# A change to a kernel

A Trainium2 kernel in raw Bass. Each change is traced through the code before it is run; then its result is given, and at the end why.

## The inputs

From the reference program:

~~~python
D_MODEL = 1024
BATCH = 1
SEQ = 256
DEPTH = 2
HEAD_DIM = 64
N_A_LAYERS = DEPTH // 2
N_B_LAYERS = DEPTH - N_A_LAYERS
DIFF_HEADS = D_MODEL // (2 * HEAD_DIM)
DIL_GROUPS = ((128, 1), (512, 4), (2048, 16))
N_GROUPS = len(DIL_GROUPS)
DIL_HEADS = D_MODEL // HEAD_DIM
D_FF = 4 * D_MODEL
ROPE_THETA = 10000.0
BLOCK = 128
LAM_STD = 0.1
EPS = 1e-6
MEM_LEN = 256
CONV_WIDTH = 256
CONV_K = 3
RET_HEADS = 4
RET_QK_DIM = 64
RET_V_DIM = 128
RET_CHUNK = 128
RET_QK = RET_HEADS * RET_QK_DIM
RET_V = RET_HEADS * RET_V_DIM
ROPE_BASE = 10000.0
SG_GROUPS = 4
SG_GROUP_DIM = 64
SG_WIDTH = SG_GROUPS * SG_GROUP_DIM
SG_CHUNK = 128
N_BRANCH = 3
XA_HEADS = 4
XA_HEAD_DIM = D_MODEL // XA_HEADS
D_FF_2 = -(-8 * D_MODEL // (3 * 256)) * 256
IN_WIDTHS = (CONV_WIDTH, CONV_WIDTH, CONV_WIDTH,
             RET_QK, RET_QK, RET_V, RET_V,
             2 * SG_WIDTH,
             N_BRANCH * D_MODEL)
IN_COLS = int(sum(IN_WIDTHS))
_drawn_inputs = setup_inputs
def setup_inputs(seed=0):
    out = dict(first_inputs(seed))
    for name, value in second_inputs(seed + 1).items():
        if name != "x":
            out[name + "_2"] = value
    return out
def setup_inputs(seed=0):
    import zlib
    import numpy as np
    out = dict(_drawn_inputs(seed))
    spreads = {}
    factors = {'a_k_gain': 3.268,
     'a_lam_q1': 8.0,
     'a_sub_gain': 2.84,
     'kv_norm': 8.0,
     'kv_k_gain': 8.0,
     'b_norm': 8.0,
     'b_q_gain': 8.0,
     'norm_mix_2': 3.604,
     'ret_gn_2': 8.0,
     'sg_ln_2': 8.0,
     'norm_xa_2': 8.0,
     'norm_mem_2': 8.0,
     'norm_ffn_2': 5.353,
     'final_norm_2': 2.854}
    for name, (base, spread) in spreads.items():
        noise = np.random.default_rng([zlib.crc32(name.encode()), seed]).standard_normal(out[name].shape)
        drawn = base * np.exp(spread * noise) if base else spread * noise
        out[name] = __import__('jax').numpy.asarray(drawn.astype(out[name].dtype))
    for name, factor in factors.items():
        out[name] = (out[name] * factor).astype(out[name].dtype)
    return out
~~~

## The kernel

This version passes the check below. Parts that the changes do not touch are left out, as marked.

~~~python
import math
from contextlib import ExitStack
import numpy as np
import concourse.bass as bass
from concourse import mybir
from concourse.alu_op_type import AluOpType as ALU
ACT = mybir.ActivationFunctionType
F32, F32R, BF16, I32 = mybir.dt.float32, mybir.dt.float32r, mybir.dt.bfloat16, mybir.dt.int32
X = mybir.AxisListType.X
P = 128
EPS = 1e-6
RAW, SPLIT = 3, 3
# ... lines 13 to 28 left out
    def mark(self, name, key=None, by=1):
        s = self.sem(name)
        self.count[name] += by
        if key is not None:
            assert key not in self.seen, key
            self.seen[key] = (name, self.count[name])
        return s, by
    def at(self, *key):
        if self.known is None:
            self.asked.add(key)
            return self.sem("unknown"), 1
        name, value = self.known[key]
        return self.sem(name), value
# ... lines 42 to 61 left out
def build(nc, a, a_c, out, known):
    S, D = a["x"].shape[1:]
    T = S // P
    KD = D // P
# ... lines 66 to 70 left out
    with ctx:
        M = Marks(nc, ctx, known)
        mark, at = M.mark, M.at
# ... lines 74 to 84 left out
        hT = [(sb(f"hT{i}_hi", [P, KD, S], F32R), sb(f"hT{i}_lo", [P, KD, S], F32R)) for i in range(2)]
# ... lines 86 to 94 left out
        rst = sb("rst", [P, 8])
# ... lines 96 to 100 left out
        WORK = 14208
        work, work_r = sb_twice("work", [P, WORK])
# ... lines 103 to 112 left out
        ps = ctx.enter_context(nc.psum_tensor("ps", [P, 8, 512], F32))
# ... lines 114 to 135 left out
        def unit_weights(u):
            kind, g, i = u
# ... lines 138 to 160 left out
        MB = len(tiles)
        for half in range(2):
# ... lines 163 to 194 left out
        qkT = [take(4, S) for _ in range(2)]
        vbuf = [take(T, 512) for _ in range(2)]
        pr = take(2, 384)
        prT = [take(2, 384) for _ in range(2)]
        grows = vbuf[0][:, 0, 0:256].rearrange("p (t c) -> p t c", t=2)
        up_s, up_q = qk_raw
# ... lines 201 to 206 stand in the diff
        b_o = nat[:, 0, :].rearrange("p (k s) -> p k s", k=4)
# ... lines 208 to 215 stand in the diff
        gbc = heads_in[:, 0:2 + 2 * G3]
        lamv = heads_in[:, 2 + 2 * G3:]
        mst, dst = take(T, 16), take(T, 16)
# ... lines 219 to 225 left out
        kmT = take(KD, S)
# ... lines 227 to 235 left out
        on = kmf[:, 0:T * 512].rearrange("p (t c) -> p t c", t=T)
# ... lines 237 to 239 left out
        q_hi, q_lo = [pn_r[:, KD * S * j:KD * S * (j + 1)].rearrange("p (k s) -> p k s", k=KD) for j in range(2)]
        k_hi = wide_r[:, 0:KD * S].rearrange("p (k s) -> p k s", k=KD)
# ... lines 242 to 265 left out
        def gcol(name, k):
            return gT[:, grow[name] + k:grow[name] + k + 1]
# ... lines 268 to 291 left out
        turned_at = {}
        B_PRODUCTS, B_MEM, B_OUT = 36, 44, 48
# ... lines 294 to 297 left out
        B_MEM_TURNS = {61: 0, 70: 1}
        last_turn = {}
        def bank_of(u):
            own = u - turned_at["b x"] - T if "b x" in turned_at else -1
            return DN[own][0] if 0 <= own < T else TB + u % 2
# ... lines 303 to 312 left out
        def _(sp):
            for dst_ap, src, key in ((grows[0:N1, 0, :], a["rows"][0:N1], None), (grows[0:N2, 1, :], a["rows"][N1:N1 + N2], None),
                                     (ident[:], a_c["c_ident"], ("constants",))):
                sp.dma_start(dst_ap, src).then_inc(*mark("constants_loaded", key, 16))
            for m, (kc, cols, srcs) in enumerate(tiles):
                slot = m % RAW
                if m >= RAW:
                    sp.wait_ge(*at("lo", m - RAW))
                view = raw[:, slot, :].rearrange("p (k n) -> p k n", k=kc)
                if m < 2:
                    for t in range(T):
                        last = sp.dma_start(x[:, t, m * 512:(m + 1) * 512], a["x"][0, t * P:(t + 1) * P, m * 512:(m + 1) * 512])
                        last.then_inc(*mark(f"x_loaded{m}", ("xload", m) if t == T - 1 else None, 16))
                if m == 0:
                    src = srcs[0][0]
                    sp.dma_start(view[:, 0:2], src[:, 0:2]).then_inc(*mark("first_half_landed", ("landed half",), 16))
                    sp.dma_start(view[:, 2:4], src[:, 2:4]).then_inc(*mark(f"tile_landed{slot}", ("landed", 0), 16))
                    continue
                for n, (src, c0, w) in enumerate(srcs):
                    sp.dma_start(view[:, :, c0:c0 + w], src).then_inc(
                        *mark(f"tile_landed{slot}", ("landed", m) if n == len(srcs) - 1 else None, 16))
                if m == 2:
                    for dst_ap, src, key in (
                            (cs[:], a_c["c_cs"], None), (csp, a_c["c_cs_split"], None), (heads_in, a["heads"].partition_broadcast(P), None),
                            (wide[:, 0:384 + 2 * 512], a_c["c_mask"], ("constants 2",))):
                        sp.dma_start(dst_ap, src).then_inc(*mark("constants2_loaded", key, 16))
                if m == RAW + 1:
                    sp.wait_ge(*at("masks"))
                    sp.dma_start(memr, a["mem_2"][0].rearrange("(t p) d -> p t d", p=P)).then_inc(
# ... lines 342 to 349 stand in the diff
                    sp.wait_ge(*at("final", t, n))
                    sp.dma_start(out[0, t * P:(t + 1) * P, cols], fin[:, t, cols]).then_inc(*mark("stored", ("stored", t, n), 16))
            sp.wait_ge(*at("stored", T - 1, 1))
        @block.tensor
        def _(pe):
            c = Walk()
            def transposes(srcs):
                u = c.tu
                if u >= 2 and bank_of(u) >= TB and bank_of(u) < SC:
                    pe.wait_ge(*at("T free", u - 2))
                for j, s in enumerate(srcs):
                    n = s.shape[0]
                    ins = pe.transpose(ps[0:s.shape[1], bank_of(u), j * P:j * P + n], s, ident[0:n, 0:n])
# ... lines 363 to 367 left out
            def turn(src, nk, ready):
                for g in range(nk // 2):
                    for key in ready(g):
                        pe.wait_ge(*at(*key))
                    transposes([src[:, t, k * P:(k + 1) * P] for k in (2 * g, 2 * g + 1) for t in range(T)])
            def tile(h, k0, banks, start, stop, turned=None, free=None, mid=None, early=None, by_block=False, event="T free"):
                m = c.m
                kc, cols, _ = tiles[m]
                hi, lo = h
                if m not in PARTS:
                    pe.wait_ge(*at("lo", m))
                n = min(512, cols)
                halves = range(cols // n)
                for outer in range(T) if by_block else halves:
                    for inner in halves if by_block else range(T):
# ... lines 383 to 385 left out
                        for k in range(kc):
                            if turned is not None and t == half == 0 and k % 2 == 0:
                                pe.wait_ge(*at(event, turned + (k0 + k) // 2))
                            if m in PARTS and t == 0 and k % (kc // PARTS[m]) == 0:
                                pe.wait_ge(*at(*part("lo", m, k * PARTS[m] // kc)))
# ... lines 391 to 535 left out
            def b_hook(hook):
                half, step, p, turned = b_steps(hook)
                if p is not None:
                    b_av(half, p)
                if step is not None:
                    b_scores(half, step)
                if turned is not None:
# ... lines 543 to 552 stand in the diff
                for k0 in (0, 4):
                    m = c.m
                    pe.wait_ge(*at("lo", m))
                    for nb in range(4):
                        if k0 == 0 and nb % 2 == 0:
                            pe.wait_ge(*at("acc free", ch - 1, nb // 2))
                        for k in range(4):
                            if turned is not None and nb == 0 and k % 2 == 0:
                                pe.wait_ge(*at("T free", turned + (k0 + k) // 2))
                            w = k * 512 + nb * P
                            acc = ps[:, ACC + nb // 2, (nb % 2) * S:(nb % 2 + 1) * S]
                            wh, wl = whi[:, m % SPLIT, w:w + P], wlo[:, m % SPLIT, w:w + P]
                            xh, xl = hi[:, k0 + k, :], lo[:, k0 + k, :]
                            pe.matmul(acc, wh, xh, start=k0 == k == nb % 2 == 0, stop=False)
                            pe.matmul(acc, wh, xl, start=False, stop=False)
                            ins = pe.matmul(acc, wl, xh, start=False, stop=k0 == 4 and k == 3 and nb % 2 == 1)
                        if nb % 2:
                            ins.then_inc(*mark("products", ("acc", m, nb // 2, 0)))
                        if early is not None and k0 == 0 and nb == 1:
                            early()
                        if mid is not None and nb == 1:
                            mid(n + k0 // 4)
                    c.m += 1
                    if k0 == 4:
                        c.ch += 1
                    if slot is not None:
                        slot(n + k0 // 4)
            def mlp(v):
                G = FF // 512
                up_chunk(tx[v], lambda: x_half(v, 1))
                for j in range(1, G + 1):
                    if j < G:
                        up_chunk()
                    for i in range(2):
                        last = j == G and i == 1
                        pe.wait_ge(*at("up lo", v, j - 1, i))
# ... lines 589 to 603 left out
            for n in range(2):
                if n == 0:
                    for half in range(2):
                        for g in range(2):
                            pe.wait_ge(*at("T free", turned_at["mem", half] + g))
# ... lines 609 to 626 left out
            for n in range(B_PRODUCTS):
                ch = c.ch
                half, kind, g = b_chunk(n)
                free = (lambda t, half_: ("acc free", ch - 1, t)) if n % 2 == 0 else None
                def in_tile():
                    if n == 0:
                        x_half(2, 1)
                    b_hook(2 * n)
                tile(hT[0] if kind == "q" else hT[1], 4 * (n % 2), ACCB, n % 2 == 0, n % 2 == 1,
                     tx[2] if n < 4 else None, free, None, in_tile, event="b in" if n < 2 else "T free")
                c.ch += n % 2
                if n == 1:
# ... lines 639 to 641 left out
                    for t in range(T):
                        for r in range(4):
                            q0 = 64 * (r % 2) + 32 * t
                            ins = pe.matmul(ps[q0:q0 + 32, OB + 1, r // 2:r // 2 + 1], by_residue[:, r, :], st[:, t:t + 1], start=True, stop=True)
# ... lines 646 to 652 stand in the diff
                tile(hT[0], 4 * (n % 2), ACCB, n % 2 == 0, n % 2 == 1, None, free, None, lambda: b_hook(2 * n))
                c.ch += n % 2
                b_hook(2 * n + 1)
            ch = c.ch
            pe.wait_ge(*at("b o split"))
# ... lines 658 to 668 left out
            for l in range(L2):
# ... lines 670 to 749 left out
                def xa_scores(h):
                    pe.wait_ge(*at("q split", l, h))
                    if h >= 2:
                        pe.wait_ge(*at("xexp", l, h - 2))
                    elif h == 0:
                        pe.wait_ge(*at("keys split", l))
# ... lines 756 to 768 left out
                def xa_values(h):
                    pe.wait_ge(*at("T free", up_[h]))
                    if h >= 2:
                        pe.wait_ge(*at("xo lo", l, h - 2))
                    elif h == 0:
                        pe.wait_ge(*at("values split", l))
# ... lines 775 to 802 left out
                for h in range(2):
                    pe.wait_ge(*at("xo lo", l, h))
# ... lines 805 to 810 left out
                for h in (2, 3):
                    pe.wait_ge(*at("xo lo", l, h))
# ... lines 813 to 831 left out
        def _(act):
            c = Walk()
            sc = nc.scalar
            CP = ACT.Copy
            def split(m):
# ... lines 837 to 840 left out
                    act.wait_ge(*at("acc", m - SPLIT, T - 1, tiles[m - SPLIT][1] // 1024))
                sc.activation(whi[:, m % SPLIT, :], raw[:, m % RAW, :], CP).then_inc(*mark("hi_ready", ("hi", m)))
            def split_part(m, j):
                act.wait_ge(*at(*part_landed(m, j)))
                cols = part_of(m, j)
                sc.activation(whi[:, m, cols], raw[:, m, cols], CP).then_inc(*mark("hi_ready", part("hi", m, j)))
# ... lines 847 to 849 left out
            def hi_of(dst, gain=None, n=512, by_place=False):
                u = c.tu
                act.wait_ge(*at("T", u))
                b = ps[:, bank_of(u), 0:n]
                if gain is None:
                    ins = sc.activation(dst, b, CP)
                else:
                    for j in range(2):
                        d, s = dst[:, j * S:(j + 1) * S], b[:, j * S:(j + 1) * S]
                        if by_place:
                            d, s = by_position(d), by_token(s)
                        ins = sc.activation(d, s, CP, scale=gain(j))
                ins.then_inc(*mark("hi_turned", ("T hi", u)))
                c.tu += 1
            def turn(nk, dst, gain=None, first=0, by_place=False):
                for g in range(nk // 2):
                    d = dst[0][:, first + 2 * g:first + 2 * g + 2, :].rearrange("p k s -> p (k s)")
                    hi_of(d, None if gain is None else (lambda j: gain(2 * g + j)), 512, by_place)
# ... lines 868 to 870 left out
            def kv_hi(n):
                for k in range(4 * n, 4 * n + 4):
                    u = turned_at["b x"] + k // 2
                    act.wait_ge(*at("b in", u))
                    ins = sc.activation(by_position(hT[1][0][:, k, :]), by_token(ps[:, bank_of(u), k % 2 * S:(k % 2 + 1) * S]), CP,
                                        scale=gcol("kv", k))
                    if k % 2:
                        ins.then_inc(*mark("hi_turned", ("kv hi", u)))
            def plain(dst, n=512):
# ... lines 880 to 884 left out
                sc.activation(dst, b, CP).then_inc(*mark("turned_a", ("T free", u)))
# ... lines 886 to 888 left out
            def stats(v, junk):
                for t in range(T):
# ... lines 891 to 894 left out
                    sc.activation(junk, x[:, t, :], ACT.Square, accum_out=st[:, t:t + 1]).then_inc(
# ... lines 896 to 902 left out
            def out_of_acc(fn, dst, rs=None, n=512, ts=range(T)):
# ... lines 904 to 906 left out
                for t in ts:
                    act.wait_ge(*at("acc", m, t, 0))
                    scale = 1.0 if rs is None else rs[0][:, t:t + 1]
# ... lines 910 to 932 left out
            def b_out(half, p):
                u = c.tu = turned_at["b o", half, p]
                act.wait_ge(*at("T", u))
                src = by_position(ps[:, TB + u % 2, 0:S])
                if half:
                    sc.activation(by_token(hT[1][0][:, 4 + p, :]), src, CP).then_inc(*mark("hi_turned", ("T hi", u)))
                else:
                    sc.activation(by_token(b_o[:, p, :]), src, CP).then_inc(*mark("turned_a", ("T free", u)))
            def b_hook(hook):
                half, step, p, turned = b_steps(hook)
                if p is not None:
                    b_out(half, p)
                if turned is not None:
                    c.tu = turned_at["b p", half, turned]
                    for h in range(1 if half else 2):
                        plain(b_pT[turned % 2][:, h, :])
                if step is not None:
                    b_exps(half, step)
                if hook in B_TURNS:
                    h_, g, s = B_TURNS[hook]
                    c.tu = turned_at["b", h_, g, s]
                    if h_:
                        act.wait_ge(*at("b scores", 0, 7))
# ... lines 956 to 964 stand in the diff
                    if kind == "v":
                        if half and g == 0:
                            act.wait_ge(*at("b av", 0, 3))
                        out_of_acc(CP, lambda tt: b_v[g][:, tt, :], (rsp, ("rsp",)))
# ... lines 969 to 971 left out
                    i, s = NA + G3 * half + g, int(kind == "k")
                    out_of_acc(CP, lambda tt: qk_raw[s][:, tt, :])
                    for tt in range(T):
                        act.wait_ge(*at("acc free", c.ch - 1, tt))
                        act.wait_ge(*(at("sq read", i, 0) if s else at("sq read", i - 1, 1)))
                        sc.activation(sq[:, tt, :], qk_raw[s][:, tt, :], ACT.Square).then_inc(
                            *mark("squares", ("sq", i, s, tt)))
                elif n < B_PRODUCTS + 4:
                    k = (n - B_PRODUCTS) // 2
                    if k:
                        act.wait_ge(*at("sq read", NU - 1, 1))
                    for b in range(2):
                        act.wait_ge(*at("acc", MB + n, b, 0))
                        sc.activation(k2s[k][:, b, :], ps[:, ACC + b, :], CP).then_inc(*mark("acc_out_a", ("acc free", c.ch, b)))
                    same[("mem keys", 1, k)] = ("acc free", c.ch, 1)
                    c.ch += 1
                else:
                    k = (n - B_PRODUCTS - 4) // 2
# ... lines 990 to 1001 left out
            def mlp(v, l):
                G = FF // 512
                for j in range(G + 1):
                    if j < G:
# ... lines 1006 to 1011 left out
                        for b in range(2):
                            act.wait_ge(*at("acc", m, b, 0))
                            sc.activation(up_s[:, b, :], ps[:, ACC + b, :], ACT.Relu).then_inc(*mark("acc_out_a", ("acc free", c.ch, b)))
                        c.ch += 1
                        for b in range(2):
                            act.wait_ge(*at("up", v, j, b))
                            k = 4 * (j % 2) + 2 * b
                            sc.activation(hT[1][0][:, k:k + 2, :].rearrange("p k s -> p (k s)"), up_q[:, b, :], CP).then_inc(
# ... lines 1020 to 1027 left out
            sc.activation(identb[:], ident[:], CP)
            act.wait_ge(*at("gains"))
            turn(2, hT[0], lambda k: gcol("a_norm", k))
            split_part(0, 0)
            turn(2, hT[0], lambda k: gcol("a_norm", 2 + k), 2)
# ... lines 1033 to 1038 left out
            def a_turned(n):
# ... lines 1040 to 1044 left out
                            plain(qkT[s][:, 2 * g:2 * g + 2, :].rearrange("p k s -> p (k s)"))
                    if 4 <= s <= 7:
                        c.tu = turned_at["p", i, s - 4]
                        plain(prT[s % 2][:, 0, :], 384)
# ... lines 1049 to 1055 stand in the diff
                        turn(4, hT[0], lambda k: gcol("sub", 0), 4 * i)
            def a_products(n):
                if n < A_UNITS:
                    i, s = n // 6, n % 6 // 2
                    if s == 2:
                        out_of_acc(CP, lambda tt: vbuf[i][:, tt, :], rs_of(0))
# ... lines 1062 to 1068 left out
                    out_of_acc(CP, lambda tt: qk_raw[s][:, tt, :], rs_of(0))
                    for tt in range(T):
# ... lines 1071 to 1075 left out
                        sc.activation(sq[:, tt, :], qk_raw[s][:, tt, :], ACT.Square).then_inc(
                            *mark("squares", ("sq", i, s, tt)))
                elif n < A_UNITS + 4:
                    k = 4 * ((n - A_UNITS) // 2)
                    for b in range(2):
                        act.wait_ge(*at("acc", n, b, 0))
                        sc.activation(kms[:, k + 2 * b:k + 2 * b + 2, :].rearrange("p k s -> p (k s)"), ps[:, ACC + b, :], CP).then_inc(
                            *mark("acc_out_a", ("acc free", c.ch, b)))
                    same[("mem keys", 0, k // 4)] = ("acc free", c.ch, 1)
# ... lines 1085 to 1090 stand in the diff
                act.wait_ge(*at("sq read", 1, 1))
                if i:
                    act.wait_ge(*at("o sq read", 0))
                for t in range(T):
                    act.wait_ge(*at("av", i, 3))
                    if i == 0:
                        sc.activation(nat[:, t, 0:512], ps[:, OB + t, :], CP).then_inc(*mark("heads_out", ("o out", 0, t)))
                for t in range(T):
# ... lines 1099 to 1101 left out
                    sc.activation(sq[:, t, :], src, ACT.Square).then_inc(*mark("squares", ("o sq", i, t)))
            for n in range(A_OUT):
# ... lines 1104 to 1113 left out
                if n == 0:
                    act.wait_ge(*at("constants 2"))
                    sc.activation(maskb[:], wide[:, 0:384 + 2 * 512], CP).then_inc(
# ... lines 1117 to 1119 left out
                if n == 5:
                    act.wait_ge(*at("lam dots"))
                    sc.activation(lamt[:, 2:4], lamt[:, 0:2], ACT.Exp).then_inc(*mark("lam_exps", ("lam exps",)))
                a_turned(n)
                if n == 2:
                    act.wait_ge(*at("mem"))
                    for t in range(T):
                        if t:
                            act.wait_ge(*at("sumsq m", 0, t - 1))
                        sc.activation(wide[:, T * D:T * D + D], memr[:, t, :], ACT.Square, accum_out=st[:, 4 + t:5 + t]).then_inc(
                            *mark("sumsq", ("sumsq m", 0, t)))
                if n == 5:
                    act.wait_ge(*at("rs mem", 0))
# ... lines 1133 to 1135 left out
                    ins.then_inc(*mark("mem_scaled_a", ("mem scaled",)))
# ... lines 1137 to 1140 left out
            act.wait_ge(*at("mem stored", 0))
            for n in range(B_OUT):
# ... lines 1143 to 1152 left out
                if n == B_PRODUCTS + 1:
                    act.wait_ge(*at("acc", MB + B_PRODUCTS - 1, T - 1, 0))
                    for p in range(4):
                        act.wait_ge(*at("T free", turned_at["b o", 0, p]))
                    sc.activation(hT[1][0][:, 0:4, :].rearrange("p k s -> p (k s)"), b_o.rearrange("p k s -> p (k s)"), CP).then_inc(
# ... lines 1158 to 1161 left out
            act.wait_ge(*at("mem stored", 1))
            mlp(3, 1)
            junk2 = pnf[:, 4608:5632]
            for l in range(L2):
# ... lines 1166 to 1185 left out
                for t in range(T):
                    act.wait_ge(*at("acc free", c.ch - 1, t)); act.wait_ge(*at("acc free", c.ch - 2, t))
                    sc.activation(pn[:, t, 2304:2816], pn[:, t, 2304:2816], ACT.Gelu_apprx_tanh).then_inc(
                        *mark("gelus", ("gelu", l, t)))
                for t in range(T):
                    if l:
                        act.wait_ge(*at("y", l - 1, 2, t, 1))
                    sc.activation(gates[:, t, 2560:3072], pn[:, t, 1792:2304], ACT.Sigmoid).then_inc(
                        *mark("silus", ("sig g", l, t)))
                for gi in range(6):
# ... lines 1196 to 1209 left out
                    if gi == 2:
                        for t in range(T):
                            act.wait_ge(*at("ret av", l, 1))
                            sc.activation(on[:, t, :], ps[:, OB + t, :], CP).then_inc(
                                *mark("heads_out", ("ret out", l, t)))
                    if gi == 3:
                        for t in range(T):
                            act.wait_ge(*at("ret centred", l, t))
                            sc.activation(rop[:, t, :], on[:, t, :], ACT.Square).then_inc(
# ... lines 1219 to 1222 left out
                def memory_hi(to, loaded, name):
                    act.wait_ge(*at("mem back", l))
                    for t in range(T):
                        act.wait_ge(*at("merged", l, t, 1))
                    sc.activation(to, loaded, CP).then_inc(*mark("memory_hi", (name, l)))
# ... lines 1228 to 1236 left out
                def xq_hi(h):
                    act.wait_ge(*at("acc", c.m - 1, h % 2, 0))
                    sc.activation(q_hi[:, 2 * h:2 * h + 2, :].rearrange("p k s -> p (k s)"), ps[:, ACC + h % 2, :], CP).then_inc(
# ... lines 1240 to 1254 left out
                def xo_hi(h):
                    act.wait_ge(*at("xav", l, h))
                    sc.activation(hT[1][0][:, 2 * h:2 * h + 2, :].rearrange("p k s -> p (k s)"), ps[:, OB + h % 2, :], CP).then_inc(
# ... lines 1258 to 1329 left out
        def _(dve):
            c = Walk()
            vec = nc.vector
            def split(m):
# ... lines 1334 to 1337 left out
                vec.tensor_tensor(wlo[:, m % SPLIT, :], raw[:, m % RAW, :], whi[:, m % SPLIT, :], ALU.subtract).then_inc(
                    *mark("lo_ready", ("lo", m)))
            def split_part(m, j):
# ... lines 1341 to 1343 left out
                vec.tensor_tensor(wlo[:, m, cols], raw[:, m, cols], whi[:, m, cols], ALU.subtract).then_inc(
# ... lines 1345 to 1348 left out
            def lo_of(hi, lo, gain=None, n=512, by_place=False):
                u = c.tu
                dve.wait_ge(*at("T hi", u))
                b = ps[:, bank_of(u), 0:n]
                if gain is None:
                    ins = vec.tensor_tensor(lo, b, hi, ALU.subtract)
                else:
                    for j in range(2):
                        s = slice(j * S, (j + 1) * S)
                        l_, b_, h_ = lo[:, s], b[:, s], hi[:, s]
                        if by_place:
                            l_, b_, h_ = by_position(l_), by_token(b_), by_position(h_)
                        ins = vec.scalar_tensor_tensor(l_, b_, gain(j), h_, ALU.mult, ALU.subtract)
                ins.then_inc(*mark("lo_turned", ("b in" if by_place else "T free", u)))
                c.tu += 1
            def turn(nk, h, gain=None, first=0, by_place=False):
                for g in range(nk // 2):
                    hi, lo = [b[:, first + 2 * g:first + 2 * g + 2, :].rearrange("p k s -> p (k s)") for b in h]
                    lo_of(hi, lo, None if gain is None else (lambda j: gain(2 * g + j)), 512, by_place)
# ... lines 1368 to 1370 left out
            def kv_lo(n):
                for k in range(4 * n, 4 * n + 4):
                    u = turned_at["b x"] + k // 2
                    dve.wait_ge(*at("kv hi", u))
                    hi, lo = [by_position(h[:, k, :]) for h in hT[1]]
# ... lines 1376 to 1412 left out
            def rotate_heads(i, s):
                kind, g, _h = units[i]
# ... lines 1415 to 1488 left out
            def b_hook(hook, between=None):
                half, step, p, turned = b_steps(hook)
                if p is not None and half:
                    u = turned_at["b o", half, p]
                    dve.wait_ge(*at("T hi", u))
                    vec.tensor_tensor(by_token(hT[1][1][:, 4 + p, :]), by_position(ps[:, TB + u % 2, 0:S]),
                                      by_token(hT[1][0][:, 4 + p, :]), ALU.subtract).then_inc(*mark("lo_turned", ("T free", u)))
                if step is not None:
                    b_maxes(half, step)
                if between is not None:
                    between()
                if turned is not None and half:
                    u = turned_at["b p", half, turned] + 1
                    dve.wait_ge(*at("T", u))
                    vec.tensor_copy(b_pT[turned % 2][:, 1, :], ps[:, TB + u % 2, :]).then_inc(*mark("turned_v", ("T free", u)))
# ... lines 1504 to 1512 stand in the diff
                tick()
            def add_chunk(v, n, m):
                for t in range(T):
# ... lines 1516 to 1520 left out
            def chunks_to_x(v, second_half=False):
                tick()
                if second_half:
                    turn(4, hT[1], None, 4)
# ... lines 1525 to 1528 left out
            def down_to_x(v, scale=None):
                def add_half(n):
                    for t in range(T):
                        dve.wait_ge(*at("acc", last, t, n))
                        xx = x[:, t, n * 512:(n + 1) * 512]
                        if scale is None:
                            ins = vec.tensor_tensor(xx, ps[:, DN[t][n], :], xx, ALU.add)
                        else:
                            ins = vec.scalar_tensor_tensor(xx, ps[:, DN[t][n], :], scale[:, t:t + 1], xx, ALU.mult, ALU.add)
# ... lines 1538 to 1543 left out
            def mlp(v, l):
                G = FF // 512
                for j in range(G + 1):
                    if j == 0:
                        x_half(v, 1)
                    if j < G:
                        tick()
                        tick()
                        for b in range(2):
                            if j:
                                dve.wait_ge(*at("up lo", v, j - 1, b))
# ... lines 1555 to 1558 left out
                        for b in range(2):
                            dve.wait_ge(*at("up hi", v, j, b))
                            k = 4 * (j % 2) + 2 * b
                            hi, lo = [h[:, k:k + 2, :].rearrange("p k s -> p (k s)") for h in hT[1]]
                            vec.tensor_tensor(lo, up_q[:, b, :], hi, ALU.subtract).then_inc(*mark("up_lo", ("up lo", v, j, b)))
# ... lines 1564 to 1592 left out
            vec.tensor_scalar(gcol("sub", 0), gcol("sub", 0), 1.0 - LAM_INIT, None, ALU.mult).then_inc(
# ... lines 1594 to 1612 left out
            for n in range(A_OUT):
# ... lines 1614 to 1644 left out
                    norm_o(0)
                if n == O_TURNS[0]:
                    c.tu = turned_at["o", 0]
                    turn(4, hT[0], lambda k: gcol("sub", 0))
# ... lines 1649 to 1655 stand in the diff
            for t in range(T):
                dve.wait_ge(*at("acc", A_OUT - 1, t, 0))
                xx = x[:, t, 512:1024]
                vec.tensor_tensor(xx, ps[:, SC + t, :], xx, ALU.add).then_inc(*mark("residual", ("x", 1, t, 1)))
            mlp(1, 0)
            for n in range(B_OUT):
# ... lines 1662 to 1664 left out
                elif n == B_OUT - 1:
                    c.ch = turned_at["B chunks"] - 1
                    add_chunk(3, 0, MB + n - 1)
# ... lines 1668 to 1671 left out
                if 0 < n <= B_PRODUCTS:
                    half, kind, g = b_chunk(n - (n % 2 == 0))
                    i, s = NA + G3 * half + g, int(kind == "k")
                    if kind != "v" and n % 2:
                        second = lambda: heads_rms(i, s)
                    elif kind != "v":
                        first, second = (lambda: rotate_heads(i, s)), (lambda: rotate_sums(i, s))
                if n == 1:
                    dve.wait_ge(*at("sums split"))
                    vec.tensor_scalar(msp[:, 0], ps[:, OB + 1, 0:T], 1.0 / D, EPS, ALU.mult, ALU.add).then_inc(*mark("row_means", ("row mean",)))
                b_hook(2 * n, first)
# ... lines 1683 to 1693 stand in the diff
                    vec.tensor_tensor(lo, b_o.rearrange("p k s -> p (k s)"), hi, ALU.subtract).then_inc(*mark("o_split", ("b o split",)))
            c.ch = turned_at["B chunks"]
            c.tu = turned_at["B end"] - 2
            x_half(3, 0)
            for t in range(T):
                dve.wait_ge(*at("acc", MB + B_OUT - 1, t, 0))
# ... lines 1700 to 1702 left out
            for l in range(L2):
# ... lines 1704 to 1730 left out
                vec.tensor_tensor(hT[1][1][:, 0:2, :], y, hT[1][0][:, 0:2, :], ALU.subtract).then_inc(*mark("conv_steps", ("conv", l)))
# ... lines 1732 to 1740 left out
                for gi in range(6):
# ... lines 1742 to 1777 left out
                    if gi == 2:
                        for t in range(T):
# ... lines 1780 to 1784 left out
                            vec.tensor_tensor(o, o, bc(mean, 2, P), ALU.subtract).then_inc(*mark("gn_steps", ("ret centred", l, t)))
# ... lines 1786 to 1838 left out
                def memory_lo(loaded, lo, hi, hi_key, key):
                    dve.wait_ge(*at(hi_key, l))
                    vec.tensor_tensor(lo, loaded, hi, ALU.subtract).then_inc(*mark("memory_lo", (key, l)))
# ... lines 1842 to 1848 left out
                def xq_lo(h):
                    dve.wait_ge(*at("q hi", l, h))
                    hi, lo = [b[:, 2 * h:2 * h + 2, :].rearrange("p k s -> p (k s)") for b in (q_hi, q_lo)]
                    vec.tensor_tensor(lo, ps[:, ACC + h % 2, :], hi, ALU.subtract).then_inc(*mark("q_split", ("q split", l, h)))
# ... lines 1853 to 1859 left out
                def xmax(h):
# ... lines 1861 to 1866 left out
                    vec.tensor_tensor(mx[:, o:o + 2], big, rst[:, 6:8], ALU.mult).then_inc(*mark("negmaxes", ("xnegmax", l, h)))
# ... lines 1868 to 1874 left out
                def xo_lo(h):
                    dve.wait_ge(*at("xo hi", l, h))
                    hi, lo = [b[:, 2 * h:2 * h + 2, :].rearrange("p k s -> p (k s)") for b in hT[1]]
                    vec.tensor_tensor(lo, ps[:, OB + h % 2, :], hi, ALU.subtract).then_inc(*mark("o_split", ("xo lo", l, h)))
# ... lines 1879 to 1911 left out
                    dve.wait_ge(*at("acc", turned_at["xa tile", l], t, 0))
# ... lines 1913 to 1958 left out
        def _(pool):
# ... lines 1960 to 1982 left out
            for i in range(NA):
                for s in range(2):
                    head_roots(i, s)
                    if i == s == 0:
                        for t in range(T):
                            pool.wait_ge(*at("sumsq m", 0, t))
# ... lines 1989 to 1994 stand in the diff
            for k in range(2):
                pool.wait_ge(*at("mem keys", 0, k))
            pool.dma_start(mem_keys[0], kms.rearrange("p k s -> p (k s)")).then_inc(*mark("mem_stored", None, 16))
            for k in range(2):
                pool.wait_ge(*at("mem values", 0, k))
            pool.dma_start(mem_values[0], vms.rearrange("p t d -> p (t d)")).then_inc(*mark("mem_stored", ("mem stored", 0), 16))
# ... lines 2001 to 2003 left out
            for hook in range(2 * B_OUT):
                half, step, _p, _t = b_steps(hook)
                if step is not None:
                    b_shares(half, step)
                n = hook // 2
                if hook % 4 == 3 and n < B_PRODUCTS:
                    half, kind, g = b_chunk(n)
                    if kind != "v":
                        head_roots(NA + G3 * half + g, int(kind == "k"))
            for k in range(2):
                pool.wait_ge(*at("mem keys", 1, k))
                pool.dma_start(mem_keys[1][:, 1024 * k:1024 * (k + 1)], k2s[k].rearrange("p t c -> p (t c)")).then_inc(
                    *mark("mem_stored", None, 16))
            for k in range(2):
                pool.wait_ge(*at("mem values", 1, k))
# ... lines 2019 to 2023 left out
            for l in range(L2):
# ... lines 2025 to 2037 left out
                pool.wait_ge(*at("mem stored", l))
                pool.wait_ge(*at("T", turned_at["on", l] + 1))
                pool.dma_start(kmf, mem_keys[l]).then_inc(*mark("mem_back", None, 16))
                pool.dma_start(vmf, mem_values[l]).then_inc(*mark("mem_back", ("mem back", l), 16))
# ... lines 2042 to 2045 left out
                g_.tensor_scalar(rst[:, 6:8], rst[:, 4:6], -1.0, 0.0, ALU.mult, ALU.add).then_inc(*mark("xroots", ("xroot", l)))
# ... lines 2047 to 2058 left out
    T = S // P
# ... lines 2060 to 2086 left out
def kernel(**inputs):
    import concourse.bacc as bacc
    from concourse.bass_utils import run_bass_kernel_spmd
    S, G3 = inputs["x"].shape[1], inputs["kv_k_gain"].shape[0]
# ... lines 2091 to 2108 left out
~~~

## The check

Each version is built for the chip and then run in the instruction-level simulator with its race detector on. The run must end, and the outputs must be finite and agree with the reference within bounds. A version can fail by a data race, a semaphore race, a deadlock, NaN or inf, wrong values, a read of memory that it has not written, or a refusal by the build. The simulator fills memory that was never written with NaN and refuses most reads of bytes that still belong to an earlier tile.

## Change 1, to the kernel above

~~~diff
--- before.py
+++ after.py
@@ -201,6 +201,7 @@
         memr = wide[:, 0:T * D].rearrange("p (t d) -> p t d", t=T)
         kms = wide[:, T * D:T * D + KD * S].rearrange("p (k s) -> p k s", k=KD)
         vms = wide[:, T * D + KD * S:2 * T * D + KD * S].rearrange("p (t d) -> p t d", t=T)
+        mem_t = vms.rearrange("p t d -> p (t d)").rearrange("p (k s) -> p k s", k=KD)
         b_qkT = [[wide[:, (2 * g + s) * 4 * S:(2 * g + s + 1) * 4 * S].rearrange("p (k s) -> p k s", k=4) for s in range(2)]
                  for g in range(G3)]
         b_v = [vbuf[0], vbuf[1], nat[:, 1, :].rearrange("p (t c) -> p t c", t=T)]
@@ -208,8 +209,9 @@
         b_pT = [v.rearrange("p k s -> p (k s)").rearrange("p (h c) -> p h c", h=2) for v in qkT]
         p_at = off[0] - 6 * 384
         b_pr = [work[:, p_at + 1024 * j:p_at + 1024 * (j + 1)].rearrange("p (h c) -> p h c", h=2) for j in range(2)]
-        mem2 = work[:, p_at - 2 * 2 * 512 - 2 * 4 * S:p_at - 2 * 2 * 512].rearrange("p (t d) -> p t d", t=T)
+        mem2 = work[:, p_at - 2 * 2 * 512 - 2 * 4 * S:p_at - 2 * 2 * 512].rearrange("p (k s) -> p k s", k=KD)
         k2s, v2s = (qk_raw[0], sq), (roped, qk_raw[1])
+        mem_turned = nc.dram_tensor("mem_turned", [P, KD * S], F32, kind="Internal").ap()
         mem_keys = [nc.dram_tensor(f"mem_keys{l}", [P, KD * S], F32, kind="Internal").ap() for l in range(L2)]
         mem_values = [nc.dram_tensor(f"mem_values{l}", [P, T * D], F32, kind="Internal").ap() for l in range(L2)]
         heads_in = take(6 + 2 * G3, 64)
@@ -342,8 +344,8 @@
                         *mark("mem_loaded", ("mem",), 16))
                 if m == MB + 29:
                     sp.wait_ge(*at("b av", 0, 3))
-                    sp.dma_start(mem2, a["mem_2"][0].rearrange("(t p) d -> p t d", p=P)).then_inc(
-                        *mark("mem_loaded", ("mem 2",), 16))
+                    sp.wait_ge(*at("mem turned stored"))
+                    sp.dma_start(mem2.rearrange("p k s -> p (k s)"), mem_turned).then_inc(*mark("mem_loaded", ("mem 2",), 16))
             for t in range(T):
                 for n in range(2):
                     cols = slice(n * 512, (n + 1) * 512)
@@ -543,10 +545,6 @@
                     b_turn_p(half, turned)
                 if hook in B_TURNS:
                     b_turn(*B_TURNS[hook])
-                if hook in B_MEM_TURNS:
-                    n = B_MEM_TURNS[hook]
-                    turned_at["mem 2", n] = c.tu
-                    turn(mem2[:, :, n * 512:(n + 1) * 512], 4, lambda g: [("mem scaled 2",)])
             def up_chunk(turned=None, early=None, slot=None, n=0, mid=None, h=hT[0]):
                 ch = c.ch
                 hi, lo = h
@@ -646,7 +644,10 @@
                     ins.then_inc(*mark("sums_turned", ("sums split",)))
                 b_hook(2 * n + 1)
             for n in range(B_PRODUCTS, B_PRODUCTS + 4, 2):
-                up_chunk(turned_at["mem 2", 0] if n == B_PRODUCTS else None, None, lambda n_: b_hook(2 * n_ + 1), n, lambda n_: b_hook(2 * n_))
+                if n == B_PRODUCTS:
+                    for k in range(1, KD, 2):
+                        pe.wait_ge(*at("mem 2 split", k))
+                up_chunk(None, None, lambda n_: b_hook(2 * n_ + 1), n, lambda n_: b_hook(2 * n_))
             for n in range(B_PRODUCTS + 4, B_MEM):
                 ch = c.ch
                 free = (lambda t, half_: ("acc free", ch - 1, t)) if n % 2 == 0 else None
@@ -956,9 +957,12 @@
                     for j in range(2):
                         plain(b_qkT[g][s][:, 2 * j:2 * j + 2, :].rearrange("p k s -> p (k s)"))
                 if hook in B_MEM_TURNS:
-                    n = B_MEM_TURNS[hook]
-                    c.tu = turned_at["mem 2", n]
-                    turn(4, hT[0], lambda k: gcol("mem1", 4 * n + k), 4 * n)
+                    if B_MEM_TURNS[hook] == 0:
+                        act.wait_ge(*at("mem 2"))
+                        act.wait_ge(*at("acc", MB + 29, T - 1, 0))
+                    for k in range(4 * B_MEM_TURNS[hook], 4 * B_MEM_TURNS[hook] + 4):
+                        sc.activation(hT[0][0][:, k, :], mem2[:, k, :], CP, scale=gcol("mem1", k)).then_inc(
+                            *mark("memory_hi", ("mem 2 hi", k)))
             def b_products(n):
                 if n < B_PRODUCTS:
                     half, kind, g = b_chunk(n)
@@ -1049,7 +1053,11 @@
                 if n in MEM_TURNS:
                     half = MEM_TURNS[n]
                     c.tu = turned_at["mem", half]
-                    turn(4, hT[1], lambda k: gcol("mem0", 4 * half + k), 4 * half)
+                    for k in range(4 * half, 4 * half + 4, 2):
+                        u = c.tu
+                        hi_of(hT[1][0][:, k:k + 2, :].rearrange("p k s -> p (k s)"), lambda j: gcol("mem0", k + j))
+                        sc.activation(mem_t[:, k:k + 2, :].rearrange("p k s -> p (k s)"), ps[:, bank_of(u), :], CP).then_inc(
+                            *mark("memory_kept", ("mem kept", u)))
                 for i in range(NA):
                     if n == O_TURNS[i]:
                         c.tu = turned_at["o", i]
@@ -1085,6 +1093,8 @@
                     c.ch += 1
                 else:
                     k = (n - A_UNITS - 4) // 2
+                    if k == 0:
+                        act.wait_ge(*at("mem turned stored"))
                     out_of_acc(CP, lambda tt: vms[:, tt, 512 * k:512 * k + 512])
                     same[("mem values", 0, k)] = ("acc free", c.ch - 1, 1)
             def a_squares(i):
@@ -1504,9 +1514,10 @@
                 if step is not None:
                     b_reciprocal(half, step)
                 if hook in B_MEM_TURNS:
-                    n = B_MEM_TURNS[hook]
-                    c.tu = turned_at["mem 2", n]
-                    turn(4, hT[0], lambda k: gcol("mem1", 4 * n + k), 4 * n)
+                    for k in range(4 * B_MEM_TURNS[hook], 4 * B_MEM_TURNS[hook] + 4):
+                        dve.wait_ge(*at("mem 2 hi", k))
+                        vec.scalar_tensor_tensor(hT[0][1][:, k, :], mem2[:, k, :], gcol("mem1", k), hT[0][0][:, k, :],
+                                                 ALU.mult, ALU.subtract).then_inc(*mark("memory_lo", ("mem 2 split", k)))
             def last_to_x(v):
                 x_half(v, 0)
                 add_chunk(v, 1, c.m)
@@ -1649,7 +1660,10 @@
                 if n in MEM_TURNS:
                     half = MEM_TURNS[n]
                     c.tu = turned_at["mem", half]
-                    turn(4, hT[1], lambda k: gcol("mem0", 4 * half + k), 4 * half)
+                    for k in range(4 * half, 4 * half + 4, 2):
+                        dve.wait_ge(*at("mem kept", c.tu))
+                        hi, lo = [h[:, k:k + 2, :].rearrange("p k s -> p (k s)") for h in hT[1]]
+                        lo_of(hi, lo, lambda j: gcol("mem0", k + j))
             c.ch = turned_at["A chunks"]
             c.tu = turned_at["A end"] - 2
             x_half(1, 0)
@@ -1683,11 +1697,6 @@
                 b_hook(2 * n + 1, second)
                 if n < 2:
                     kv_lo(n)
-                if n == 29:
-                    dve.wait_ge(*at("mem 2"))
-                    for t in range(T):
-                        ins = vec.tensor_scalar(mem2[:, t, :], mem2[:, t, :], rst[:, 4 + t:5 + t], None, ALU.mult)
-                    ins.then_inc(*mark("mem_scaled", ("mem scaled 2",)))
                 if n == B_PRODUCTS + 1:
                     dve.wait_ge(*at("b o hi"))
                     hi, lo = [h[:, 0:4, :].rearrange("p k s -> p (k s)") for h in hT[1]]
@@ -1989,6 +1998,11 @@
                         settle(pool, g_.tensor_scalar(rst[:, 4:6], st[:, 4:6], 1.0 / D, EPS, ALU.mult, ALU.add), "memory_root", "mem mean")
                         g_.tensor_tensor(rst[:, 4:6], rst[:, 4:6], power[:].to_broadcast([P, T]), ALU.pow).then_inc(
                             *mark("memory_root", ("rs mem", 0)))
+                    if i == 1 and s == 0:
+                        for half in range(2):
+                            pool.wait_ge(*at("mem kept", turned_at["mem", half] + 1))
+                        pool.dma_start(mem_turned, mem_t.rearrange("p k s -> p (k s)")).then_inc(
+                            *mark("mem_stored", ("mem turned stored",), 16))
             pool.wait_ge(*at("o sq read", 0))
             settle(pool, g_.tensor_scalar(st[:, 48:56], st[:, 40:48], 1.0 / P, EPS, ALU.mult, ALU.add), "o_roots", "o mean", 0)
             g_.tensor_tensor(st[:, 48:56], st[:, 48:56], power[:].to_broadcast([P, 8]), ALU.pow).then_inc(*mark("o_roots", ("ro", 0)))
~~~

### Trace

1. Hunks in order, with T=2, D=1024, KD=8, S=256.
 - `mem_t`: a view of `vms`, columns 4096..6143 of `wide`, as (8, 256).
 - `mem2` becomes (k s) over the same 2048 columns of `work`. New DRAM tensor `mem_turned`, [128, 2048] F32.
 - SP at `m == MB + 29`: adds a wait on "mem turned stored", and the load into `mem2` now comes from `mem_turned`.
 - PE: the layer-1 memory transposes go. Before the first `up_chunk` of B memory, waits on ("mem 2 split", 1, 3, 5, 7).
 - ACT `b_hook`: writes `hT[0][0]` from `mem2`, four k per hook, at hooks 61 and 70, semaphore `memory_hi`.
 - ACT memory turns in A: `hi_of` plus a second copy of the bank into `mem_t`, semaphore `memory_kept`.
 - ACT before the first value chunk: a wait on "mem turned stored".
 - DVE `b_hook`: writes `hT[0][1]`, semaphore `memory_lo`. DVE A turns wait on "mem kept". The scaling at n == 29 goes.
 - Pool after `head_roots(1, 0)`: a DMA from `mem_t` to `mem_turned`, semaphore `mem_stored` by 16.

2. Does `mem_t` hit live bytes? `memr` is columns 0..2047, the square junk 2048..3071, `kms` 2048..4095 and the masks 0..1407. All lie below 4096. `vms` is written only after ACT passes `at("mem turned stored")`. The overlap closes if that wait really means the DMA has finished; see step 7.

3. Values kept: the transposes read `memr` after "mem scaled", so the bank holds the memory already multiplied by the row root. `mem_t` gets it without the gain. The later `scale=gcol("mem1", k)` then gives gain times normalised memory, so the removed DVE scaling is not missed. For k=0, u is `turned_at["mem",0]` and the copy covers k=0,1; for k=2, u+1 covers k=2,3; half 1 ends with k=6,7. The lambdas read k inside the call that gets them. The values close.

4. PSUM in the A turns: ACT reads the bank twice, and DVE reads the same bank and quadrants. By the Trainium skill's PSUM page, reads by two engines collide too. Can DVE start while ACT does the second copy? `dve.wait_ge(*at("mem kept", c.tu))` stands before `lo_of`, and the increment sits on the second copy. PE reuses the bank after "T free" from `lo_of`, which is later still. `hi_of` advances `c.tu`, but u was saved first. Closed.

5. B side. ACT writes `hT[0][0][:, 0]` after "mem 2" and ("acc", MB+29, T-1, 0). Tile 29 is a stop tile (`n % 2 == 1`). Is a q tile still to come? `b_chunk` is left out, so whether tiles 30..35 read `hT[0]` is not shown. A q,k-first order in each half would put the last q tile at 27; nothing printed settles it. DVE waits on ("mem 2 hi", k), uses one tensor input, one pointer scalar and `hT[0][0]`, all starting at partition 0. PE waits for k=1,3,5,7, and DVE marks `memory_lo` in k order, so 7 covers all. `memory_hi` and `memory_lo` are raised by one engine each. Removing four transposes takes two pairs of units away, so `u % 2` parity stays; `turned_at` is recorded as PE walks. Closed except for the unseen order.

6. Pool waits for both "mem kept" keys between `head_roots(1, 0)` and `head_roots(1, 1)`. Could ACT's half-1 memory turn depend on the latter? `MEM_TURNS` is left out; memory is scaled at n=5 and the keys begin at n=12, so the turn lies between. No cycle shows in the printed lines.

7. Semaphore `mem_stored`. Increments in Pool order:
 - the new DMA: +16, key "mem turned stored", value 16;
 - `pool.dma_start(mem_keys[0], ...)`: +16, value 32;
 - `pool.dma_start(mem_values[0], ...)`: +16, value 48, key ("mem stored", 0).
 ACT waits for 16. Can the second DMA be in flight before the first is complete? Pool issues it after ("mem keys", 0, 0) and ("mem keys", 0, 1), which `same` maps to ACT's "acc free" for the key chunks. Those copies come in the branch `n < A_UNITS + 4`, before ACT reaches the `else` branch with the new wait. So ACT has not yet learned that DMA 1 is done when it releases DMA 2. Pool itself has no printed wait on "mem turned stored", and SP's wait is far later, at MB+29.

8. Would some other edge order them? Pool's `o sq read` wait, its settles and the key waits concern compute, not the DMA. Lines 2001 to 2003 stand after both stores. Both stores are on the Pool queue; does that queue order completion? The Trainium skill's DMA page says two DMAs through the same engine are not ordered, and that with two in flight on one semaphore a wait can pass through the later DMA's early engine increments. Here `mem_stored >= 16` can be met by a mixture, for example 12 from `mem_turned` and 4 from `mem_keys`.

9. Consequence: ACT may write `vms`, the bytes of `mem_t`, while the first DMA still reads them. Long key products make that unlikely in time, but no edge excludes it. Elsewhere each intermediate DMA wait has its own semaphore: `first_half_landed` beside `tile_landed0`, and `x_loaded0` beside `x_loaded1`. Before the change `mem_stored` was waited on only at group totals: layer 0's total is 32, and ACT's wait for it at the head of the B loop precedes the layer-1 key copies that release the next stores.

10. Remaining: SP's wait for 16 also names the intermediate value, but it comes after "b av" of half 0, downstream of ACT's ("mem stored", 0) wait at 48, so it is safe. The DRAM tensor has its only write before that read.

11. The one printed fault is the intermediate wait on `mem_stored` while the key store may already be adding to it. It holds in the ordering graph on every schedule and is met in layer A, before the B-side accesses. The data race on `mem_t` follows from the same gap and is less direct. The forecast is a semaphore race; the unseen `b_chunk` and `MEM_TURNS` carry smaller risks.

Verdict before the run: it fails with a semaphore race (chance of passing: 17 in 100).

### Result

The version failed with a semaphore race.

~~~text
SemaphoreRace: Activation (I-11443) waits for semaphore $112 mem_stored >= 16, which can be met by Pool (I-16307) (incremented it to 16) and also by Pool (I-16319) (incremented it to 32): on hardware the wait may pass after either.
~~~

## Trying a fix

Step 7 found it: Activation's wait is the one for "mem turned stored", Pool's increment to 16 is the `mem_turned` store, and its increment to 32 is the `mem_keys[0]` store. The first store needs a semaphore of its own; a Pool wait would also delay the key store.

~~~diff
--- before.py
+++ after.py
@@ -2003,5 +2003,5 @@
                             pool.wait_ge(*at("mem kept", turned_at["mem", half] + 1))
                         pool.dma_start(mem_turned, mem_t.rearrange("p k s -> p (k s)")).then_inc(
-                            *mark("mem_stored", ("mem turned stored",), 16))
+                            *mark("mem_turned_stored", ("mem turned stored",), 16))
             pool.wait_ge(*at("o sq read", 0))
             settle(pool, g_.tensor_scalar(st[:, 48:56], st[:, 40:48], 1.0 / P, EPS, ALU.mult, ALU.add), "o_roots", "o mean", 0)
~~~

Only one DMA raises the new semaphore, so 16 means that `mem_t` has been read, for ACT and for SP alike. The layer-0 total on `mem_stored` returns to 32, as in the passing version. The cost is one more semaphore. What may still show is a fault behind the first: the left-out `b_chunk` could place a q tile after tile 29 and race on `hT[0]`. The printed order makes that less likely than a pass. Chance of passing: 87 in 100.

The patched version passed the check.

The run confirms that the separate semaphore is enough for the simulator; the patched version was not run on a chip. The patch cures the fault: it adds no wait, costs one more semaphore, and still lets the two stores be in flight together. A Pool wait before the key store would also mend it, but it would keep the two stores apart; it would delay the key store only where the first store was not yet complete. "The printed order makes that less likely" is unsupported: `b_chunk` is left out, and that remark guesses at it.

## Why change 1 failed

An increment that a wait does not count is safe when it is ordered after that wait or after the increments that the wait counted. The key store's increment is ordered after neither: Pool issues it after ACT's key copies, which come before ACT's wait, and no printed line makes Pool wait for the first store. The message names that increment, and the Trainium skill's DMA page says that a later DMA's early increments can fill such a count. Before the change, the printed waits on `mem_stored` were for a layer's total alone. On a chip, ACT could overwrite `vms`, the bytes of `mem_t`, while the first DMA still reads them. The skill page allows that; not run.

The trace in hindsight. Steps 7 and 8 decided it, and they hold.

One sentence of step 9 is too broad: `mem_loaded` carries both the "mem" and the "mem 2" load and is waited on at both values, which is safe because the second load is issued after the first wait has passed. Step 2 left the overlap open until step 7, rightly.

Step 5 rested on the left-out `b_chunk` and step 6 on the left-out `MEM_TURNS`. The patched version keeps both pieces of code, so its pass settles those doubts for the simulator only.

To carry over. When a wait names an intermediate value of a semaphore, check that each increment which the wait does not count is ordered after that wait or after the increments that it counts. An increment ordered after neither may meet the count in their place.
